# A change to a kernel

A Trainium2 kernel in raw Bass. Each change is traced through the code before it is run; then its result is given, and at the end why.

## The inputs

From the reference program:

~~~python
D_MODEL = 1024
BATCH = 1
SEQ = 1024
DEPTH = 1
CTX_LEN = 256
GRID_W = 64
EXPAND = 2
D_INNER = EXPAND * D_MODEL
D_FOURIER = D_INNER // 4
FOURIER_GROUP = 64
N_FOURIER_GROUPS = D_FOURIER // FOURIER_GROUP
D_SSD = D_INNER - D_FOURIER
SSD_HEAD_DIM = 64
N_SSD_HEADS = D_SSD // SSD_HEAD_DIM
N_BC_GROUPS = 4
HEADS_PER_GROUP = N_SSD_HEADS // N_BC_GROUPS
D_STATE = 128
CONV_K = 3
CONV_CH = D_SSD + 2 * N_BC_GROUPS * D_STATE
CHUNK = 128
D_PROJ = 2 * D_FOURIER + D_SSD + CONV_CH + 2 * N_SSD_HEADS
PROJ_SPLITS = (D_FOURIER, 2 * D_FOURIER, 2 * D_FOURIER + D_SSD, 2 * D_FOURIER + D_SSD + CONV_CH)
EPS = 1e-6
CHUNK_2 = 64
Q_BLOCK = 128
HEAD_DIM = 64
N_HEADS_FOX = 8
N_HEADS_DSA = 8
IDX_HEADS = 8
IDX_DIM = 64
TOPK_MAX = 256
ROPE_THETA = 10000.0
N_GROUPS = 4
EXPERTS_PER_GROUP = 8
N_EXPERTS = N_GROUPS * EXPERTS_PER_GROUP
TOP_K_INNER = 2
D_EXPERT = 512
W_FOX = N_HEADS_FOX * HEAD_DIM
W_DSA = N_HEADS_DSA * HEAD_DIM
_drawn_inputs = setup_inputs
def setup_inputs(seed=0):
    out = dict(first_inputs(seed))
    for name, value in second_inputs(seed + 1).items():
        if name != "x":
            out[name + "_2"] = value
    return out
def setup_inputs(seed=0):
    import zlib
    import numpy as np
    out = dict(_drawn_inputs(seed))
    spreads = {}
    factors = {'ctx': 8.0,
     'c_ctx': 8.0,
     'norm_w': 2.689,
     'conv_b': 5.427,
     'd_skip': 4.883,
     'ssd_norm_w': 3.558,
     'b_fourier': 8.0,
     'ada_b_2': 3.384,
     'norm1_g_2': 6.25,
     'norm2_g_2': 3.134,
     'b_gate_2': 8.0,
     'qn_fox_2': 8.0,
     'kn_fox_2': 8.0,
     'qn_dsa_2': 8.0,
     'kn_dsa_2': 8.0,
     'router_b_grp_2': 7.9,
     'router_b_exp_2': 8.0}
    for name, (base, spread) in spreads.items():
        noise = np.random.default_rng([zlib.crc32(name.encode()), seed]).standard_normal(out[name].shape)
        drawn = base * np.exp(spread * noise) if base else spread * noise
        out[name] = __import__('jax').numpy.asarray(drawn.astype(out[name].dtype))
    for name, factor in factors.items():
        out[name] = (out[name] * factor).astype(out[name].dtype)
    return out
~~~

## The kernel

This version passes the check below. Parts that the changes do not touch are left out, as marked.

~~~python
import numpy as np
import concourse.bass as bass
from concourse import mybir
from contextlib import ExitStack
F32, R32, I32 = mybir.dt.float32, mybir.dt.float32r, mybir.dt.int32
U32 = mybir.dt.uint32
ALU, ACT, AX = mybir.AluOpType, mybir.ActivationFunctionType, mybir.AxisListType
D, SEQ, CTX, P, KD = 1024, 1024, 256, 128, 8
NT, NC = SEQ // P, CTX // P
TOK = SEQ + CTX
DF, DS, NBC, NST = 512, 1536, 4, 128
NH, HP, HG = 24, 64, 6
CONV, GRID_H, GRID_W = 2560, 16, 64
# ... lines 14 to 19 stand in the diff
TOPK, NAH, HD = 256, 8, 64
DONE = -3e38
NE, NG, EG, DE = 32, 4, 8, 512
SPILLS = 2 * SEQ // P
SLOT_TILES = NE + SPILLS
# ... lines 25 to 30 left out
        self.sem, self.unit, self.n = sem, unit, 0
    def up(self):
        self.n += 1
        return self.sem, self.unit
    def at(self, k):
        assert k > 0
        return self.sem, k * self.unit
# ... lines 38 to 42 left out
        self.pe, self.dve, self.act, self.pool, self.sp = nc.tensor, nc.vector, nc.scalar, nc.gpsimd, nc.sync
        self.retired, self.clears = [], 0
        self.arrived, self.cleared = nc.alloc_semaphore("stage_left"), nc.alloc_semaphore("semaphores_cleared")
        self.bank = ctx.enter_context(nc.psum_tensor("banks", [P, 8, 512], F32))
# ... lines 47 to 56 left out
class Stage:
    def __init__(self, core, until=None):
        self.core, self.stack, self.signals = core, ExitStack(), []
        self.until = until or (core.pe, core.dve, core.act, core.pool, core.sp)
    def sb(self, name, shape, dt=F32, **where):
        return self.stack.enter_context(self.core.nc.sbuf_tensor(name, shape, dt, **where))
    def both(self, name, shape, **where):
        with self.core.nc.sbuf_tensor(name + "_raw", shape, F32, **where) as raw:
            pass
        return raw, self.stack.enter_context(self.core.nc.sbuf_tensor(name, shape, R32, **where))
    def sem(self, name, unit=1):
        s = self.core.nc.alloc_semaphore(name)
        self.signals.append(Signal(s, unit))
        return self.signals[-1]
    def dma(self, name):
        return self.sem(name, 16)
    def pair(self, name):
        return [self.dma(f"{name}{b}") for b in range(2)]
# ... lines 75 to 78 left out
        core = self.core
# ... lines 80 to 85 left out
def row(ap):
    return ap.partition_broadcast(P)
def over(ap, axis, n):
    a = ap.unsqueeze(axis)
    shape = list(a.shape)
    shape[axis] = n
    return a.to_broadcast(shape)
def heads(ap):
    return ap.rearrange("p (h d) -> p h d", d=HP)
# ... lines 95 to 100 left out
        last = pe.matmul(out, a, b, start=start and n == 0, stop=stop and n == len(pairs) - 1)
# ... lines 102 to 106 left out
        last = pe.transpose(o, a, ident)
    return last
def constants():
    k = np.arange(P)
    mats = np.stack([k[:, None] == k, k[:, None] <= k, k[:, None] >= k, k[:, None] > k, k[:, None] < k,
# ... lines 112 to 114 left out
    scale = 1.0 / np.sqrt(SEQ * 64.0)
# ... lines 116 to 131 left out
    t = {"mats": s.sb("mats", [P, 6, P]), "eps": s.sb("eps", [P, 1]), "zero": s.sb("zero", [P, 1]), "dt": s.sb("dt", [P, NT + NC, 2 * NH]),
         "logits": s.sb("logits", [P, NT, 36]), "weight": s.sb("weight", [P, 2, NT]), "slot": s.sb("slot", [P, 2, NT], I32),
         "slot_weight": s.sb("slot_weight", [P, SLOT_TILES]),
         "expert": s.sb("expert", [P, SPILLS], I32), "live": s.sb("live", [P, 1], I32), "ids": s.sb("ids", [P, SLOT_TILES], I32)}
# ... lines 136 to 141 left out
class Ring:
    PIECES = 8
    def __init__(self, core, s, dram):
        self.core, self.dram = core, dram
        self.raw = [s.sb(f"w_raw{b}", [P, KD, 256]) for b in range(3)]
        self.raw_in = [s.dma(f"w_raw_in{b}") for b in range(3)]
    def load(self, p, free=None):
        sp, g = self.core.sp, p - self.PIECES
# ... lines 150 to 153 left out
        else:
            col = 0 if g == 0 else COL_XBC + 256 * (g - 1) if g < 11 else 256 if g == 11 else COL_Z + 256 * (g - 12)
# ... lines 156 to 159 left out
def front(core, dram, tables, cs, taps, ring, hh, hl, split_first):
    pe, dve, act, pool, sp = core.pe, core.dve, core.act, core.pool, core.sp
    mats, eps = tables["mats"], tables["eps"][:, 0:1]
    with Stage(core, (dve, act, pool, sp)) as s:
# ... lines 164 to 171 left out
        summed, lined, cols_turned, flat_turned, cols_out, moded = (s.sem("n_" + k) for k in (
# ... lines 173 to 293 left out
class Splits:
    def __init__(self, core, s, ring):
        self.core, self.ring = core, ring
        self.all = s.sb("w1", [P, 2, 2, KD, 256], R32)
        self.w = [[self.all[:, b, k] for k in range(2)] for b in range(2)]
        self.halves, self.parted, self.summed = s.sem("w1_high_done"), s.sem("w1_split"), s.sem("xbc_summed")
        self.last_split = s.sem("z_last_split")
    def part(self, g):
        pool, ring, p = self.core.pool, self.ring, self.ring.PIECES + g
        pool.wait_ge(*ring.here(p))
        if g >= 2:
            pool.wait_ge(*self.summed.at(2 * g - 2))
        split_on_pool(self.core, self.w[g % 2][0], self.w[g % 2][1], ring.raw[p % 3][:], self.halves).then_inc(*self.parted.up())
def project_channels(core, dram, tables, taps, ring, splits, hh, hl, ready):
    pe, dve, act, pool, sp = core.pe, core.dve, core.act, core.pool, core.sp
    ident = tables["mats"][:, C_ID, :]
    w, parted, summed = splits.w, splits.parted, splits.summed
    tap = lambda c, j: taps[:, NCT * j + c:NCT * j + c + 1]
    CONVS = range(2, 2 + NCT)
    with Stage(core, (dve, act, pool, sp)) as s:
# ... lines 314 to 325 left out
        def part(n, half, n0, m):
            g, s_, out = n // 2, n % 2, core.bank[:, 3 * (n % 2) + half, 0:m]
            for k in range(KD):
                if (n0, k) in ready:
                    pe.wait_ge(*ready.pop((n0, k)))
                last = products(pe, out, three(*(a[:, k, 128 * s_:128 * s_ + 128] for a in w[g % 2]), *(a[:, k, n0:n0 + m] for a in (hh, hl))),
                                start=k == 0, stop=k == KD - 1)
            return last
# ... lines 334 to 362 left out
        def scalar_u(n):
            s_, i = n % 2, n // 2 // 11
# ... lines 365 to 370 left out
        def scalar(c):
            s_, n = c % 2, c + 2
# ... lines 373 to 382 left out
        def scalar_silu(c):
            s_ = c % 2
# ... lines 385 to 391 left out
        def vector(c):
            s_ = c % 2
# ... lines 394 to 436 left out
def project_tokens(core, dram, tables, cs, ring, splits, hh, hl, banks_free):
    pe, dve, act, pool, sp = core.pe, core.dve, core.act, core.pool, core.sp
    win = dram["w_in"].rearrange("(k p) n -> p k n", p=P)
    with Stage(core) as s:
# ... lines 441 to 447 left out
        bias, out = (s.sb(f"mod_{k}", [1, 512]) for k in ("bias", "out"))
        raw_in, high_done, parted = s.pair("zw_raw_in"), s.sem("zw_high_done"), s.sem("zw_split")
        aw_in, b_in, stored_mod = s.pair("mod_w_in"), s.dma("mod_bias_in"), s.dma("mod_stored")
        weighed, mod_summed, added = s.sem("mod_weighed"), s.sem("mod_summed"), s.sem("mod_added")
        summed, gated, stored = s.sem("z_summed"), s.sem("z_silu_done"), [s.dma(f"z_stored{n}") for n in range(4)]
        wd_in, wd_high, wd_split = s.dma("wd_in"), s.sem("wd_high_done"), s.sem("wd_split")
        dt_summed, dt_out, dt_turned, dt_done = (s.sem("dt_" + k) for k in ("summed", "out", "turned", "done"))
        def sync(i):
            for b in range(2):
                sp.wait_ge(*(parted.at(2 * (i - 2) + b + 1) if i >= 2 else (splits.parted.at(13), splits.last_split.at(2))[b]))
                col = COL_Z + 512 * i + 256 * b
# ... lines 459 to 527 left out
        def time_steps():
# ... lines 529 to 542 left out
            turns(pe, [(core.bank[:, 7, 2 * NH * m:2 * NH * m + 2 * NH], dtT[:, P * m:P * m + P]) for m in range(NT + NC)],
                  tables["mats"][0:2 * NH, C_ID, 0:2 * NH]).then_inc(*dt_turned.up())
# ... lines 545 to 572 left out
class Transforms:
    def __init__(self, core, s, dram, tables, t, Xs, xds, H, HB):
        self.core, self.dram, self.tables, self.t, self.Xs, self.xds, self.H, self.HB = core, dram, tables, t, Xs, xds, H, HB
# ... lines 576 to 586 left out
        self.sums = shared[0:NH, :, :].rearrange("p a (b w n) -> p (a b) w n", b=2, w=2)
# ... lines 588 to 590 left out
        self.groups_in, self.big_in, self.u_in, self.w_in = s.dma("f_groups_in"), s.dma("f_CS_in"), [s.dma(f"f_u_in{c}") for c in range(4)], s.dma("f_w_in")
        self.nought, self.folded, self.mixed, self.cos_copied, self.sin_copied = (s.sem("f_" + k) for k in (
            "nought", "folded", "mixed", "cos_copied", "sin_copied"))
        self.mid_mixed, self.mid_copied, self.f_summed, self.A_out, self.out, self.edges_out = (s.sem("f_" + k) for k in (
            "mid_mixed", "mid_copied", "summed", "A_out", "mT_done", "edges_out"))
        self.z_in, self.closed, self.biased, self.gated, self.stored = s.pair("f_z_in"), s.sem("f_closed"), s.sem("f_biased"), s.sem("f_gated"), s.pair("f_stored")
        self.bias, self.an = s.sb("s_bias", [P, 2 * NH]), s.sb("s_an", [P, 2 * NH])
# ... lines 598 to 603 stand in the diff
        state = lambda k: HB[:, k, :]
        self.steps = [(9, 1, self.back[:], self.back[:]), (8, 1, self.back[:], state(NT - 1)), (8, 0, H[:], H[:]), (9, 0, H[:], H[:])]
        self.steps += [(k, 1, state(k), state(k - 1)) for k in range(NT - 1, 0, -1)]
    def load(self):
        sp, dram = self.core.sp, self.dram
        sp.dma_start(self.bias[:], row(dram["dt_bias"].rearrange("a h -> (a h)"))).then_inc(*self.rows_in.up())
        sp.dma_start(self.an[:], row(dram["a_log"].rearrange("a h -> (a h)"))).then_inc(*self.rows_in.up())
# ... lines 611 to 617 left out
    def load_weights(self):
        sp, dram = self.core.sp, self.dram
        sp.wait_ge(*self.folded.at(12))
        sp.dma_start(self.wf, dram["w_fourier"].rearrange("(k p) n -> p k n", p=P)).then_inc(*self.w_in.up())
        sp.dma_start(self.bf, row(dram["b_fourier"])).then_inc(*self.w_in.up())
    def fold(self, c):
# ... lines 624 to 628 left out
        dve.tensor_tensor(self.odd[:, c, 1:half], u[:, c, 1:half], mirror, ALU.subtract).then_inc(*self.folded.up())
    def mix_groups(self, c):
        pe, bank = self.core.pe, self.core.bank
# ... lines 632 to 636 left out
    def copy_groups(self, t):
        act, dve, bank = self.core.act, self.core.dve, self.core.bank
        act.activation(self.AC[:, t, 0, :], bank[:, 2 * t, :], ACT.Copy).then_inc(*self.cos_copied.up())
        dve.tensor_copy(self.AC[:, t, 1, :], bank[:, 2 * t + 1, :]).then_inc(*self.sin_copied.up())
    def mid(self):
        pe, act, bank, half = self.core.pe, self.core.act, self.core.bank, self.half
# ... lines 643 to 647 left out
        act.activation(self.A_mid[:], bank[0:1, 0, :], ACT.Copy).then_inc(*self.mid_copied.up())
    def mix_tokens(self, j):
        pe, bank, half = self.core.pe, self.core.bank, self.half
# ... lines 651 to 662 left out
        act, bank, b = self.core.act, self.core.bank, 1 + 2 * (j % 2)
# ... lines 664 to 669 left out
    def mirror_tokens(self, j):
        dve, bank, half, A = self.core.dve, self.core.bank, self.half, self.A[j % 2]
# ... lines 672 to 676 left out
        dve.tensor_tensor(self.mT[:, j, SEQ - 1:half:-1], A[:, 1:half], sines[:, 1:half], ALU.subtract).then_inc(*self.out.up())
        if j == 3:
            dve.tensor_copy(self.mT[:, :, half:half + 1], bank[:, 0, 0:4].unsqueeze(2)).then_inc(*self.edges_out.up())
    def load_z(self, t):
        sp = self.core.sp
        if t == 0:
            sp.wait_ge(*self.sums_stored.at(1))
        if t >= 2:
            sp.wait_ge(*self.gated.at(t - 1))
        sp.dma_start(self.z[t % 2], self.dram["z"][P * t:P * t + P, 0:DF]).then_inc(*self.z_in[t % 2].up())
    def close(self, t):
        pe, bank = self.core.pe, self.core.bank
# ... lines 689 to 708 left out
    def time_steps(self):
        act, dve, vec, sca, p, q, n = self.core.act, self.core.dve, self.vec, self.sca, self.p, self.q, NT + NC
        act.wait_ge(*self.rows_in.at(2))
        act.activation(self.an[:], self.an[:], ACT.Exp).then_inc(*sca.up())
        dve.wait_ge(*self.rows_in.at(2))
        dve.tensor_tensor(p[:], self.tables["dt"][:], over(self.bias[:], 1, n), ALU.add).then_inc(*vec.up())
# ... lines 715 to 719 left out
        act.activation(q[:], q[:], ACT.Exp).then_inc(*sca.up())
        act.wait_ge(*sca.at(2))
        act.activation(q[:], q[:], ACT.Ln, bias=1.0).then_inc(*sca.up())
    def steps_and_sums(self):
        pe, act, dve, sp, vec, n, bank, mats, a = (self.core.pe, self.core.act, self.core.dve, self.core.sp, self.vec, NT + NC, self.core.bank,
                                                   self.tables["mats"], self.a)
        dve.wait_ge(*self.sca.at(3))
# ... lines 727 to 732 stand in the diff
        for j, c in enumerate((C_LE, C_GE, C_ONE)):
            last = pe.matmul(bank[:, 5 + j, 0:480], mats[:, c, :], a[:].rearrange("p t h -> p (t h)"), start=True, stop=True)
        last.then_inc(*self.cum_summed.up())
        pe.wait_ge(*self.mid_copied.at(1))
        for c in range(NT):
            for w, m in enumerate((C_LE, C_GE)):
                last = pe.matmul(bank[0:NH, c // 2, 256 * (c % 2) + P * w:256 * (c % 2) + P * w + P], a[:, c, NH * w:NH * w + NH],
                                 mats[:, m, :], start=True, stop=True)
        last.then_inc(*self.cum_summed.up())
        act.wait_ge(*self.cum_summed.at(2))
        act.activation(self.sums.rearrange("p c w n -> p (c w n)"), bank[0:NH, 0:4, :].rearrange("p b n -> p (b n)"), ACT.Copy).then_inc(*self.sums_copied.up())
        sp.wait_ge(*self.sums_copied.at(1))
        sp.dma_start(self.dram["cumT"].rearrange("c w (h n) -> h c w n", n=P), self.sums).then_inc(*self.sums_stored.up())
    def decays(self):
        act, dve, vec, sca, t, p, q, bank = self.core.act, self.core.dve, self.vec, self.sca, self.t, self.p, self.q, self.core.bank
        act.wait_ge(*self.cum_summed.at(1))
        dve.wait_ge(*self.cum_summed.at(1))
        for half in range(2):
            cols = slice(NH * half, NH * half + NH)
            cum = bank[:, 5 + half, 0:480].rearrange("p (t h) -> p t h", h=2 * NH)[:, :, cols]
            tot = bank[:, 7, 0:480].rearrange("p (t h) -> p t h", h=2 * NH)[:, :, cols]
            act.activation(t["ec"][:, :, cols], cum, ACT.Exp).then_inc(*sca.up())
            act.activation(t["et"][:, :, cols], tot, ACT.Exp).then_inc(*sca.up())
            dve.wait_ge(*sca.now())
            dve.tensor_copy(p[:, :, cols], cum).then_inc(*vec.up())
            dve.wait_ge(*vec.now())
            dve.tensor_tensor(q[:, :, cols], tot, p[:, :, cols], ALU.subtract).then_inc(*vec.up())
            act.wait_ge(*vec.now())
# ... lines 761 to 768 stand in the diff
        if k >= 2:
            sp.wait_ge(*self.b_summed.at(k - 1))
        sp.dma_start(self.Xs[k % 2][:], self.dram["xtok"][P * tile:P * tile + P, 0:DS + NBC * NST]).then_inc(*self.X_in[k % 2].up())
    def weigh(self, k):
        dve, (tile, way, _, _) = self.core.dve, self.steps[k]
        dve.wait_ge(*self.X_in[k % 2].at(k // 2 + 1))
        if k >= 2:
            dve.wait_ge(*self.b_summed.at(k - 1))
        dve.tensor_tensor(heads(self.xds[k % 2][:]), heads(self.Xs[k % 2][:, 0:DS]), over(self.t["dec"][:, tile, NH * way:NH * way + NH], 2, HP),
                          ALU.mult).then_inc(*self.weighed.up())
    def sum_states(self, k):
        pe, X, xd = self.core.pe, self.Xs[k % 2], self.xds[k % 2]
        pe.wait_ge(*self.weighed.at(k + 1))
# ... lines 782 to 786 left out
    def step(self, k):
# ... lines 788 to 792 left out
        dve.tensor_tensor(heads(new), heads(old), over(self.t["et"][:, tile, NH * way:NH * way + NH], 2, HP), ALU.mult).then_inc(*self.decayed.up())
# ... lines 794 to 796 left out
    def run(self):
        pe, act, dve, pool = self.core.pe, self.core.act, self.core.dve, self.core.pool
        pool.memset(self.back[:], 0.0).then_inc(*self.zeroed.up())
        pool.memset(self.H[:], 0.0).then_inc(*self.zeroed.up())
# ... lines 801 to 814 left out
        for n in range(11):
# ... lines 816 to 827 left out
            else:
                self.gate(n - 3)
                if n - 1 < NT:
                    self.load_z(n - 1)
def state_space(core, dram, tables):
    pe, dve, act, pool, sp = core.pe, core.dve, core.act, core.pool, core.sp
# ... lines 834 to 840 stand in the diff
        with Stage(core) as before:
            transforms = Transforms(core, before, dram, tables, t, Xs, xds, H, HB)
            core.clear_retired()
            transforms.run()
# ... lines 845 to 875 stand in the diff
                sp.wait_ge(*summed.at(4 * c - 4))
            sp.dma_start(xb[b][:], dram["xbcT"].rearrange("(t p) n -> p t n", p=P)[:, DS // P:, at]).then_inc(*xb_in[b].up())
# ... lines 878 to 884 stand in the diff
                sp.wait_ge(*z_used.at(c))
            sp.dma_start(zt[:], dram["z"][P * c:P * c + P, DF:DF + DS]).then_inc(*z_in.up())
        def tensor_pairs(c):
            if c:
                pe.wait_ge(*cb_done.at(c))
            pe.wait_ge(*xb_in[c % 2].at(c // 2 + 1))
            for g in range(NBC):
                last = pe.matmul(core.bank[:, 0, 128 * g:128 * g + 128], xb[c % 2][:, g, :], xb[c % 2][:, NBC + g, :], start=True, stop=True)
            last.then_inc(*cb_summed.up())
        def vector_pairs(c):
            dve.wait_ge(*cb_summed.at(c + 1))
            if c >= 2:
                dve.wait_ge(*M_done.at(4 * c - 4))
            for w in range(2):
# ... lines 899 to 934 stand in the diff
            pe.wait_ge(*xb_in[b].at(c // 2 + 1))
            if n >= 2:
# ... lines 937 to 981 stand in the diff
        def tensor_step(n):
            c, g = n // NBC, n % NBC
# ... lines 984 to 995 stand in the diff
        def gate(c):
            dve.wait_ge(*z_in.at(c + 1))
            dve.wait_ge(*gathered.at(4 * c + 4))
            dve.tensor_tensor(yts[c % 2][:], yts[c % 2][:], zt[:], ALU.mult).then_inc(*z_used.up())
        def roots(c):
# ... lines 1001 to 1003 left out
            for g in range(NBC):
                act.activation(sq[:], yts[c % 2][:, 384 * g:384 * g + 384], ACT.Square, accum_out=ss[:, g:g + 1]).then_inc(*squared.up())
                act.wait_ge(*squared.now())
            act.activation(sd[:], ss[:], ACT.Sqrt, bias=tables["eps"][:, 0:1], scale=1.0 / 384).then_inc(*rooted.up())
        def norm(c):
            yt = yts[c % 2]
# ... lines 1010 to 1012 left out
            for g in range(NBC):
                y = yt[:, 384 * g:384 * g + 384]
                last = dve.scalar_tensor_tensor(out=y, in0=y, scalar=rs[:, g:g + 1], in1=nw[:, 384 * g:384 * g + 384], op0=ALU.mult, op1=ALU.mult)
            last.then_inc(*gated.up())
# ... lines 1017 to 1040 stand in the diff
                if c + 1 < NT:
                    load_chunk(c + 1)
                if c < NT:
                    load_z(c)
            if g == 1 and c + 1 < NT:
                tensor_pairs(c + 1)
            if g == 2 and c:
# ... lines 1048 to 1055 stand in the diff
class Norm:
    def __init__(self, core, s, name, vec, rooted, sq=None):
        self.core, self.vec, self.rooted = core, vec, rooted
        self.sq = sq or s.sb(name + "_sq", [P, D])
        self.ss, self.sd, self.rs = (s.sb(f"{name}_{k}", [P, 1]) for k in ("ss", "sd", "rs"))
    def rstd(self, x, eps):
        dve, act, vec, rooted = self.core.dve, self.core.act, self.vec, self.rooted
        dve.wait_ge(*vec.now())
        dve.tensor_tensor_reduce(out=self.sq[:], in0=x, in1=x, scale=1.0 / D, scalar=0.0, op0=ALU.mult,
                                 op1=ALU.add, accum_out=self.ss[:]).then_inc(*vec.up())
        act.wait_ge(*vec.now())
        act.activation(self.sd[:], self.ss[:], ACT.Sqrt, bias=eps).then_inc(*rooted.up())
# ... lines 1068 to 1070 left out
def close_first(core, dram, tables, hh, hl, hl_raw, rows, spare, look_ahead, ahead, second):
    pe, dve, act, pool, sp = core.pe, core.dve, core.act, core.pool, core.sp
    ident = tables["mats"][:, C_ID, :]
    eps = tables["eps"][:, 0:1]
    with Stage(core) as s:
# ... lines 1076 to 1082 left out
        w_high, w_split, gate_in, rows_in = s.sem("c_w_high"), s.sem("c_w_split"), s.dma("c_gate_in"), s.dma("c_rows_in")
        mix_in, x_in, turned, m_high, m_low = s.pair("c_mix_in"), s.pair("c_x_in"), s.sem("c_turned"), s.sem("c_m_high"), s.sem("c_m_low")
        quarter, gated, added, vec, rooted = (s.sem("c_" + k) for k in ("quarter_summed", "gated", "added", "vec", "rooted"))
        x1_done, h_done, x1_stored = s.sem("c_x1_done"), s.sem("c_h_done"), s.dma("x1_stored")
# ... lines 1087 to 1096 left out
        def split_weights(p, k):
            act.wait_ge(*w_in[p][k // 2].at(1))
            act.activation(wh[p][:, k, :], raw[p][:, k, :], ACT.Copy).then_inc(*w_high.up())
            dve.wait_ge(*w_high.at(KD * p + k + 1))
            dve.tensor_tensor(wl[p][:, k, :], raw[p][:, k, :], wh[p][:, k, :].bitcast(F32), ALU.subtract).then_inc(*w_split.up())
# ... lines 1102 to 1226 left out
def angles(core, s, dram, tables, vec, gains):
    dve, act, pool, sp = core.dve, core.act, core.pool, core.sp
    inv, posi, pos = s.sb("h_inv", [P, 32]), s.sb("h_posi", [P, NT], I32), s.sb("h_pos", [P, NT])
    cos, sin, ang, red, kk = (s.sb("h_" + k, [P, NT, 32]) for k in ("cos", "sin", "ang", "red", "kk"))
    rows_in, angles_done, scaled = s.dma("h_rows_in"), s.sem("h_angles_done"), s.sem("h_gains_done")
    sp.dma_start(inv[:], row(dram["rope_inv"])).then_inc(*rows_in.up())
    with core.nc.allow_non_contiguous_dma(reason="one position a partition"):
# ... lines 1234 to 1267 left out
        self.core = core
        flat, at, self.score = flat2(rows[:]), 0, {}
# ... lines 1270 to 1278 left out
        self.found, self.equal, self.masked, self.masks_in = s.sem("i_found"), s.sem("i_equal_marked"), s.sem("i_masked"), s.dma("i_masks_kept_in")
# ... lines 1280 to 1315 left out
        e, before = (a[:, 0:L] for a in tiles[2 * (k % 2):2 * (k % 2) + 2])
# ... lines 1317 to 1339 left out
        self.core, self.hh, self.hl, self.raw, self.raw_in = core, hh, hl, raw, raw_in
# ... lines 1341 to 1343 left out
        self.high_done, self.low_done, self.summed = s.sem("p_w_high_done"), s.sem("p_w_low_done"), s.sem("p_summed")
# ... lines 1345 to 1351 left out
        sp, n = self.core.sp, 2 * i + half
# ... lines 1353 to 1355 left out
        for at, m in self.chunks[i][1]:
# ... lines 1357 to 1380 left out
        last = products(pe, self.core.bank[:, u % 4, 0:n], [p for k in ks for p in three(
            *(a[:, k, P * m:P * m + P] for a in (self.hh, self.hl)), *(a[:, k, 0:n] for a in self.w[i % 2]))], start=ks[0] == 0, stop=ks[-1] == KD - 1)
        if ks[-1] == KD - 1:
            last.then_inc(*self.summed.up())
def project_second(core, dram, tables, second, chosen, ahead):
    pe, dve, act, pool, sp = core.pe, core.dve, core.act, core.pool, core.sp
    ident, eps = tables["mats"][:, C_ID, :], tables["eps"][:, 0:1]
    with Stage(core) as s:
        o = [s.sb(f"p_o{b}", [P, 512]) for b in range(3)]
        chunks, units, width, summed, bank_read = second.chunks, second.units, second.width, second.summed, second.bank_read
# ... lines 1391 to 1547 left out
        with Stage(core) as sh:
            sq = sh.sb("p_sq", [P, 512])
            part = [[sh.sb(f"p_t_{k}{b}", [P, 4, P], R32) for k in ("high", "low")] for b in range(2)]
# ... lines 1551 to 1693 left out
        self.core, self.s, self.dram = core, s, dram
# ... lines 1695 to 1701 left out
        self.bias = self.s.sb("m_bg", [P, 2 * D], side="right")
# ... lines 1703 to 1728 left out
        pool, dram, b, two = self.core.pool, self.dram, c % 2, slice(2 * c, 2 * c + 2)
# ... lines 1730 to 1742 left out
def attend(core, dram, tables, chosen, ahead):
    pe, dve, act, pool, sp = core.pe, core.dve, core.act, core.pool, core.sp
    ident = tables["mats"][:, C_ID, :]
    with Stage(core) as s:
# ... lines 1747 to 1756 left out
        vec, values_in, keys_in = s.sem("a_vec"), s.pair("a_values_in"), s.dma("a_keys_in")
        fox_in, q_in = ahead.fox_in, s.pair("a_q_in")
        scored, exped, scaled = (s.sem("a_" + k) for k in ("scored", "exped", "scaled"))
        turned, copied, summed, closed, stored = *(s.sem("a_" + k) for k in ("turned", "copied", "summed", "closed")), s.pair("a_stored")
# ... lines 1761 to 1845 left out
        def normed(i):
# ... lines 1847 to 1849 left out
            both = prob[b][:, :, 0:L]
# ... lines 1851 to 1911 left out
        N = len(pairs)
# ... lines 1913 to 1931 left out
def merge(core, dram, tables, look_ahead, ahead):
    pe, dve, act, pool, sp = core.pe, core.dve, core.act, core.pool, core.sp
    ident, eps = tables["mats"][:, C_ID, :], tables["eps"][:, 0:1]
    with Stage(core) as s:
# ... lines 1936 to 1947 left out
        vec, rooted, biased, gates_done = (s.sem("m_" + k) for k in ("vec", "rooted", "biased", "gates_done"))
# ... lines 1949 to 1951 left out
        projected, gated, merged, closed, scaled, x2_done, h_done, routed, logits_done = (s.sem(f"m_{k}") for k in (
# ... lines 1953 to 1956 left out
        weights = lambda k: dram[k].rearrange("(k p) n -> p k n", p=P)
# ... lines 1958 to 2127 left out
def route(core, dram, tables, rows, look_ahead, here, slot_there, weighed):
    pe, dve, act, pool, sp = core.pe, core.dve, core.act, core.pool, core.sp
    with Stage(core) as s:
        new = lambda name, *shape: s.sb("r_" + name, [P, *shape])
        vec, exped, counted = s.sem("r_vec"), s.sem("r_exped"), s.sem("r_counted")
# ... lines 2133 to 2149 left out
        E = [new(f"E{j}", NT, NE) for j in range(2)]
# ... lines 2151 to 2181 left out
        of, mats = (lambda n: w32[:, 0:n, :].rearrange("p t n -> p (t n)")), tables["mats"]
# ... lines 2183 to 2247 left out
        self.core, self.s, self.dram = core, s, dram
        self.order = [(0, 0), (0, 1)] + [piece for m in range(1, FIXED) for piece in ((m, 0), (m, 1), (m - 1, 2))] + [(FIXED - 1, 2)]
        self.order += [(m, j) for m in range(FIXED, SLOT_TILES) for j in range(3)]
        self.at = {piece: n for n, piece in enumerate(self.order)}
        self.raw, self.raw_in, self.high, self.low = [], [s.dma(f"e_raw_in{b}") for b in range(RAWS)], [], []
        self.high_done, self.low_done = s.sem("e_high_done"), s.sem("e_low_done")
        self.summed = [s.sem(f"e_w{k}_summed") for k in (1, 3, 2)]
# ... lines 2255 to 2263 left out
        sp, p = self.core.sp, self.at[m, j]
# ... lines 2265 to 2284 left out
def experts(core, dram, tables, weights, y, g, gate_row, weighed):
    pe, dve, act, pool, sp = core.pe, core.dve, core.act, core.pool, core.sp
    ident = tables["mats"][:, C_ID, :]
    with Stage(core) as s:
# ... lines 2289 to 2321 left out
        def up(m, j):
            pe.wait_ge(*weights.low_done.at(weights.at[m, j] + 1))
            pe.wait_ge(*x_low.at(2 * m + 2))
            if m:
                pe.wait_ge(*(acted, gated)[j].at(m))
            wh, wl = weights.parts(m, j)
            pairs = [pair for k in range(KD) for pair in three(xh[:, k, :], xl[:, k, :], wh[:, k, :], wl[:, k, :])]
            last = products(pe, core.bank[:, j, :], pairs)
            last.then_inc(*(first, third)[j].up())
# ... lines 2331 to 2390 left out
        def gather(m):
            b = m % 2
            if m >= 2:
                pool.wait_ge(*x_turned.at(2 * m - 2))
            else:
                pool.wait_ge(*x_cleared.at(2))
            pool.indirect_dma_start(out=x[b][:], out_offset=None, in_=dram["h2"], in_offset=bass.IndirectOffsetOnAxis(
                ap=ids[:, m:m + 1].bitcast(U32), axis=0), bounds_check=SEQ - 1, oob_is_err=False).then_inc(*x_in[b].up())
# ... lines 2399 to 2500 left out
def second_block(core, dram, tables):
    pool, act, sp = core.pool, core.act, core.sp
    with Stage(core) as s:
# ... lines 2504 to 2514 left out
        weights, weighed = Weights(core, s, dram), s.sem("e_slots_weighed")
# ... lines 2516 to 2525 left out
        dram[name] = nc.dram_tensor(name, shape, F32).ap()
    with ExitStack() as ctx:
        core = Core(nc, ctx)
# ... lines 2529 to 2537 left out
    arrays, dram = {}, {}
# ... lines 2539 to 2543 left out
        dram[name] = nc.dram_tensor("in_" + name, a.shape, mybir.dt.from_np(a.dtype), kind="ExternalInput").ap()
# ... lines 2545 to 2548 left out
~~~

## The check

Each version is built for the chip and then run in the instruction-level simulator with its race detector on. The run must end, and the outputs must be finite and agree with the reference within bounds. A version can fail by a data race, a semaphore race, a deadlock, NaN or inf, wrong values, a read of memory that it has not written, or a refusal by the build. The simulator fills memory that was never written with NaN and refuses most reads of bytes that still belong to an earlier tile.

## Change 1, to the kernel above

~~~diff
--- before.py
+++ after.py
@@ -14,6 +14,7 @@
 NCT = CONV // P
 COL_Z, COL_XBC, COL_DT = 512, 2560, 5120
 EPS, FAR = 1e-6, -1e30
+TINY, HUGE = 1e-37, 3e38
 C_ID, C_LE, C_GE, C_GT, C_LT, C_ONE = range(6)
 COLS2 = 4816
 C_FQ, C_FK, C_FV, C_FL, C_DQ, C_DK, C_DV, C_IQ, C_IK, C_IW, C_GF = 0, 512, 1024, 1536, 1544, 2056, 2120, 2184, 2696, 2760, 2768
@@ -598,6 +599,7 @@
         self.p, self.q, self.a = (s.sb("s_" + k, [P, n, 2 * NH]) for k in "pqa")
         self.rows_in, self.vec, self.sca, self.cum_summed = s.dma("s_rows_in"), s.sem("s_vec"), s.sem("s_sca"), s.sem("s_cum_summed")
         self.sums_copied, self.sums_stored, self.tables_done = s.sem("s_sums_copied"), s.dma("s_sums_stored"), s.sem("s_tables_done")
+        self.logged = s.sem("s_steps_logged")
         self.back = s.sb("s_Hback", [P, DS])
         self.X_in, self.weighed, self.b_summed, self.decayed, self.stepped, self.zeroed = s.pair("b_X_in"), *(s.sem("b_" + k) for k in (
             "weighed", "summed", "decayed", "stepped", "zeroed"))
@@ -727,6 +729,9 @@
         dve.scalar_tensor_tensor(out=self.t["dt"][:], in0=self.p[:], scalar=0.0, in1=self.q[:], op0=ALU.max, op1=ALU.add).then_inc(*vec.up())
         dve.wait_ge(*vec.at(4))
         dve.scalar_tensor_tensor(out=a[:], in0=self.t["dt"][:], scalar=-1.0, in1=over(self.an[:], 1, n), op0=ALU.mult, op1=ALU.mult).then_inc(*vec.up())
+        dve.tensor_scalar(self.t["off"][:], self.t["dt"][:, 0:NT, :], TINY, None, ALU.max).then_inc(*vec.up())
+        act.wait_ge(*vec.at(6))
+        act.activation(self.t["off"][:], self.t["off"][:], ACT.Ln).then_inc(*self.logged.up())
         pe.wait_ge(*vec.at(5))
         pe.wait_ge(*self.sin_copied.at(4))
         pe.wait_ge(*self.cos_copied.at(4))
@@ -761,8 +766,8 @@
             act.activation(q[:, :, cols], q[:, :, cols], ACT.Exp).then_inc(*sca.up())
             dve.wait_ge(*sca.now())
             dve.tensor_tensor(t["dec"][:, :, cols], q[:, :, cols], t["dt"][:, :, cols], ALU.mult).then_inc(*vec.up())
-        dve.tensor_tensor(t["gap"][:], p[:, 0:NT, 0:NH], p[:, 0:NT, NH:2 * NH], ALU.subtract).then_inc(*vec.up())
-        dve.tensor_scalar(t["back"][:], p[:, 0:NT, NH:2 * NH], -1.0, None, ALU.mult).then_inc(*self.tables_done.up())
+        dve.wait_ge(*self.logged.at(1))
+        dve.tensor_tensor(t["off"][:], t["off"][:], p[:, 0:NT, :], ALU.subtract).then_inc(*self.tables_done.up())
         dve.wait_ge(*vec.now())
     def load_X(self, k):
         sp, tile = self.core.sp, self.steps[k][0]
@@ -834,7 +839,7 @@
     mats = tables["mats"]
     with Stage(core) as s:
         t = {k: s.sb("s_" + k, [P, NT + NC, 2 * NH]) for k in ("dt", "ec", "dec", "et")}
-        t.update({k: s.sb("s_" + k, [P, NT, NH]) for k in ("gap", "back")})
+        t["off"] = s.sb("s_off", [P, NT, 2 * NH])
         Xs = [s.sb(f"s_X{b}", [P, DS + NBC * NST]) for b in range(2)]
         xds = [s.sb(f"s_xd{b}", [P, DS]) for b in range(2)]
         H, HB = s.sb("s_H", [P, DS]), s.sb("s_HB", [P, NT, DS])
@@ -845,31 +850,30 @@
         core.wait_for_cleared()
         xb = [s.sb(f"s_xb{b}", [P, 2 * NBC, P]) for b in range(2)]
         cbs = [s.sb(f"s_cb{b}", [P, 2, NBC, P]) for b in range(2)]
-        sums = [s.sb(f"s_sums{b}", [P, 2, HG, P]) for b in range(2)]
-        xfs = [[s.sb(f"s_xf{b}{w}", [P, DS]) for w in range(2)] for b in range(2)]
-        E = [s.sb(f"s_E{b}", [P, HG, P]) for b in range(2)]
-        M = [[s.sb(f"s_M{b}{w}", [P, HG, P]) for w in range(2)] for b in range(2)]
+        sums = [s.sb(f"s_sums{b}", [P, 2, HG, P]) for b in range(3)]
+        M = [s.sb(f"s_M{b}", [P, 2, HG, P]) for b in range(3)]
         yts = [s.sb(f"s_y{b}", [P, DS]) for b in range(2)]
-        y2 = [s.sb(f"s_y2{w}", [P, 384]) for w in range(2)]
+        y2 = [[s.sb(f"s_y2{b}{w}", [P, 384]) for w in range(2)] for b in range(2)]
         sq, skip, nw = s.sb("s_sq", [P, 384]), s.sb("s_skip", [P, NH]), s.sb("s_nw", [P, DS])
         zt = s.sb("s_z", [P, DS])
         ss, sd, rs = (s.sb(f"s_{k}", [P, NBC]) for k in ("ss", "sd", "rs"))
         rows_in, xb_in, X_in, z_in, stored = s.dma("s_norm_rows_in"), s.pair("s_xb_in"), s.pair("s_X_in"), s.dma("s_z_in"), s.pair("s_mix_stored")
-        sums_in = s.pair("s_sums_in")
+        sums_in = [s.dma(f"s_sums_in{b}") for b in range(3)]
         cb_summed, cb_done = s.sem("cb_summed"), s.sem("cb_done")
-        diffed, E_done, M_done, timed_done, off_summed, scaled, summed, gathered = (s.sem("s_" + k) for k in (
-            "diffed", "E_done", "M_done", "timed", "y_off_summed", "y_off_scaled", "y_summed", "y_gathered"))
+        exped, M_done, off_summed, scaled, summed, gathered = (s.sem("s_" + k) for k in (
+            "exped", "M_done", "y_off_summed", "y_off_scaled", "y_summed", "y_gathered"))
         skipped, weighed, stepping, stepped = (s.sem("s_" + k) for k in ("skipped", "weighed", "H_summed", "H_stepped"))
         vec, z_used, squared, rooted, gated = (s.sem("s_" + k) for k in ("gate_vec", "z_used", "squared", "rooted", "gated"))
         MASK = (mats[:, C_LE, :], mats[:, C_GE, :])
-        N = NBC * NT
+        N, STEPS = NBC * NT, NBC * (NT - 1)
         col = lambda k, c, a, n=1: t[k][:, c, a:a + n]
+        part = lambda n: slice(384 * (n % NBC), 384 * (n % NBC) + 384)
         def load_sums(n):
             c, g = n // NBC, n % NBC
-            if n >= 2:
-                sp.wait_ge(*diffed.at(n - 1))
-            sp.dma_start(sums[n % 2][:].rearrange("p w h n -> p w (h n)"),
-                         row(dram["cumT"][c, :, HG * P * g:HG * P * g + HG * P])).then_inc(*sums_in[n % 2].up())
+            if n >= 3:
+                sp.wait_ge(*exped.at(n - 2))
+            sp.dma_start(sums[n % 3][:].rearrange("p w h n -> p w (h n)"),
+                         row(dram["cumT"][c, :, HG * P * g:HG * P * g + HG * P])).then_inc(*sums_in[n % 3].up())
         def load_chunk(c):
             b, at = c % 2, slice(P * c, P * c + P)
             if c >= 2:
@@ -878,7 +882,6 @@
             if c >= 2:
                 sp.wait_ge(*stepping.at(4 * c - 4))
                 sp.wait_ge(*skipped.at(c - 1))
-                sp.wait_ge(*timed_done.at(2 * c - 2))
             sp.dma_start(Xs[b][:], dram["xtok"][at, 0:DS + NBC * NST]).then_inc(*X_in[b].up())
         def load_z(c):
             if c:
@@ -899,36 +902,23 @@
                 last = dve.tensor_tensor(cbs[c % 2][:, w, :, :], core.bank[:, 0, :].rearrange("p (g n) -> p g n", g=NBC),
                                          over(MASK[w], 1, NBC), ALU.mult)
             last.then_inc(*cb_done.up())
-        def differences(n):
-            c, g = n // NBC, n % NBC
-            dve.wait_ge(*sums_in[n % 2].at(n // 2 + 1))
-            if n >= 2:
-                dve.wait_ge(*M_done.at(n - 1))
-            for h in range(HG):
-                last = dve.scalar_tensor_tensor(out=E[n % 2][:, h, :], in0=sums[n % 2][:, 0, h, :], scalar=col("gap", c, HG * g + h),
-                                                in1=sums[n % 2][:, 1, h, :], op0=ALU.subtract, op1=ALU.min)
-            last.then_inc(*diffed.up())
         def exponents(n):
             c, g = n // NBC, n % NBC
-            act.wait_ge(*diffed.at(n + 1))
-            for h in range(HG):
-                last = act.activation(E[n % 2][:, h, :], E[n % 2][:, h, :], ACT.Exp, bias=col("back", c, HG * g + h))
-            last.then_inc(*E_done.up())
+            act.wait_ge(*sums_in[n % 3].at(n // 3 + 1))
+            if n >= 3:
+                act.wait_ge(*summed.at(n - 2))
+            for w in range(2):
+                for h in range(HG):
+                    last = act.activation(M[n % 3][:, w, h, :], sums[n % 3][:, w, h, :], ACT.Exp, bias=col("off", c, NH * w + HG * g + h))
+            last.then_inc(*exped.up())
         def weights(n):
             c, g = n // NBC, n % NBC
-            dve.wait_ge(*E_done.at(n + 1))
+            dve.wait_ge(*exped.at(n + 1))
             dve.wait_ge(*cb_done.at(c + 1))
-            if n >= 2:
-                dve.wait_ge(*summed.at(n - 1))
             for w in range(2):
-                last = dve.tensor_tensor(M[n % 2][w][:], E[n % 2][:], over(cbs[c % 2][:, w, g, :], 1, HG), ALU.mult)
+                last = dve.scalar_tensor_tensor(out=M[n % 3][:, w, :, :], in0=M[n % 3][:, w, :, :], scalar=HUGE, in1=over(cbs[c % 2][:, w, g, :], 1, HG),
+                                                op0=ALU.min, op1=ALU.mult)
             last.then_inc(*M_done.up())
-        def timed(w, c):
-            b = c % 2
-            dve.wait_ge(*X_in[b].at(c // 2 + 1))
-            if c >= 2:
-                dve.wait_ge(*summed.at(4 * c - 4))
-            dve.tensor_tensor(heads(xfs[b][w][:]), heads(Xs[b][:, 0:DS]), over(col("dt", c, NH * w, NH), 2, HP), ALU.mult).then_inc(*timed_done.up())
         def from_states(n):
             c, g, y0 = n // NBC, n % NBC, 2 + 3 * (n % 2)
             b = c % 2
@@ -937,45 +927,44 @@
                 pe.wait_ge(*scaled.at(n - 1))
             if c:
                 pe.wait_ge(*stepped.at(n - 3))
-            pe.matmul(core.bank[:, y0 + 1, 0:384], xb[b][:, NBC + g, :], H[:, 384 * g:384 * g + 384], start=True, stop=True)
-            pe.matmul(core.bank[:, y0 + 2, 0:384], xb[b][:, NBC + g, :], HB[:, c, 384 * g:384 * g + 384], start=True, stop=True).then_inc(*off_summed.up())
+            pe.matmul(core.bank[:, y0 + 1, 0:384], xb[b][:, NBC + g, :], H[:, part(n)], start=True, stop=True)
+            pe.matmul(core.bank[:, y0 + 2, 0:384], xb[b][:, NBC + g, :], HB[:, c, part(n)], start=True, stop=True).then_inc(*off_summed.up())
         def scale(n):
             c, g, y0 = n // NBC, n % NBC, 2 + 3 * (n % 2)
-            act.wait_ge(*off_summed.at(n + 1))
-            if n:
-                act.wait_ge(*summed.at(n))
+            dve.wait_ge(*off_summed.at(n + 1))
+            if n >= 2:
+                dve.wait_ge(*summed.at(n - 1))
             for w in range(2):
-                for h in range(HG):
-                    at = slice(HP * h, HP * h + HP)
-                    last = act.activation(y2[w][:, at], core.bank[:, y0 + 1 + w, at], ACT.Copy, scale=col("ec", c, NH * w + HG * g + h))
+                last = dve.tensor_tensor(heads(y2[n % 2][w][:]), heads(core.bank[:, y0 + 1 + w, 0:384]), over(col("ec", c, NH * w + HG * g, HG), 2, HP), ALU.mult)
             last.then_inc(*scaled.up())
         def within_chunk(n):
             c, g, y0 = n // NBC, n % NBC, 2 + 3 * (n % 2)
             pe.wait_ge(*M_done.at(n + 1))
-            pe.wait_ge(*timed_done.at(2 * c + 2))
+            pe.wait_ge(*X_in[c % 2].at(c // 2 + 1))
             if n >= 2:
                 pe.wait_ge(*gathered.at(n - 1))
             for h in range(HG):
                 c0 = HP * (HG * g + h)
                 for w in range(2):
-                    pe.matmul(core.bank[:, y0, HP * h:HP * h + HP], M[n % 2][w][:, h, :], xfs[c % 2][w][:, c0:c0 + HP], start=h == 0 and w == 0, stop=False)
+                    pe.matmul(core.bank[:, y0, HP * h:HP * h + HP], M[n % 3][:, w, h, :], Xs[c % 2][:, c0:c0 + HP], start=h == 0 and w == 0, stop=False)
         def both(n):
             pe.wait_ge(*scaled.at(n + 1))
             for w in range(2):
-                last = pe.matmul(core.bank[:, 2 + 3 * (n % 2), 0:384], mats[:, C_ID, :], y2[w][:], start=False, stop=w == 1)
+                last = pe.matmul(core.bank[:, 2 + 3 * (n % 2), 0:384], mats[:, C_ID, :], y2[n % 2][w][:], start=False, stop=w == 1)
             last.then_inc(*summed.up())
         def gather(n):
             c, g, y0 = n // NBC, n % NBC, 2 + 3 * (n % 2)
-            y = yts[c % 2][:, 384 * g:384 * g + 384]
+            y = yts[c % 2][:, part(n)]
             dve.wait_ge(*summed.at(n + 1))
             dve.wait_ge(*skipped.at(c + 1))
             dve.tensor_tensor(y, y, core.bank[:, y0, 0:384], ALU.add).then_inc(*gathered.up())
         def skip_and_weigh(c):
             b = c % 2
             pool.wait_ge(*X_in[b].at(c // 2 + 1))
-            if c >= 2:
-                pool.wait_ge(*stepping.at(4 * c - 4))
-            pool.tensor_tensor(heads(xds[b][:]), heads(Xs[b][:, 0:DS]), over(col("dec", c, 0, NH), 2, HP), ALU.mult).then_inc(*weighed.up())
+            if c < NT - 1:
+                if c >= 2:
+                    pool.wait_ge(*stepping.at(4 * c - 4))
+                pool.tensor_tensor(heads(xds[b][:]), heads(Xs[b][:, 0:DS]), over(col("dec", c, 0, NH), 2, HP), ALU.mult).then_inc(*weighed.up())
             if c >= 2:
                 pool.wait_ge(*stored[b].at(c // 2))
             pool.tensor_tensor(heads(yts[b][:]), heads(Xs[b][:, 0:DS]), over(skip[:], 2, HP), ALU.mult).then_inc(*skipped.up())
@@ -984,12 +973,13 @@
             pe.wait_ge(*weighed.at(c + 1))
             if n:
                 pe.wait_ge(*stepped.at(n))
-            pe.matmul(core.bank[:, 1, 0:384], Xs[c % 2][:, DS + NST * g:DS + NST * g + NST], xds[c % 2][:, 384 * g:384 * g + 384],
+            pe.matmul(core.bank[:, 1, 0:384], Xs[c % 2][:, DS + NST * g:DS + NST * g + NST], xds[c % 2][:, part(n)],
                       start=True, stop=True).then_inc(*stepping.up())
         def vector_step(n):
             c, g = n // NBC, n % NBC
-            state = H[:, 384 * g:384 * g + 384]
+            state = H[:, part(n)]
             dve.wait_ge(*stepping.at(n + 1))
+            dve.wait_ge(*off_summed.at(n + 1))
             dve.tensor_tensor(heads(state), heads(state), over(col("et", c, HG * g, HG), 2, HP), ALU.mult).then_inc(*vec.up())
             dve.wait_ge(*vec.now())
             dve.tensor_tensor(state, state, core.bank[:, 1, 0:384], ALU.add).then_inc(*stepped.up())
@@ -1017,24 +1007,35 @@
         def store(c):
             act.wait_ge(*gated.at(c + 1))
             act.dma_start(dram["mix"][P * c:P * c + P, DF:DF + DS], yts[c % 2][:]).then_inc(*stored[c % 2].up())
-        load_chunk(0), load_sums(0), load_sums(1)
+        load_sums(0), load_chunk(0), load_sums(1)
         sp.dma_start(skip[:], row(dram["d_skip"])).then_inc(*rows_in.up())
         sp.dma_start(nw[:], row(dram["ssd_norm_w"])).then_inc(*rows_in.up())
-        load_chunk(1), load_z(0)
+        load_sums(2), load_chunk(1), load_z(0)
         pool.wait_ge(*rows_in.at(2))
         dve.wait_ge(*rows_in.at(2))
-        tensor_pairs(0), skip_and_weigh(0), skip_and_weigh(1)
-        differences(0), exponents(0), differences(1), exponents(1), timed(0, 0), timed(1, 0), vector_pairs(0), weights(0)
+        tensor_pairs(0), from_states(0), skip_and_weigh(0), skip_and_weigh(1)
+        exponents(0), exponents(1), vector_pairs(0), scale(0), weights(0)
         for n in range(N + 1):
             c, g = n // NBC, n % NBC
-            if n:
-                gather(n - 1), vector_step(n - 1)
             if n < N:
-                from_states(n), scale(n), within_chunk(n), tensor_step(n), both(n)
+                within_chunk(n)
+                if n + 1 < N:
+                    from_states(n + 1)
+                if n < STEPS:
+                    tensor_step(n)
+                both(n)
+            if n + 2 < N:
+                exponents(n + 2)
+            if n + 3 < N:
+                load_sums(n + 3)
             if n + 1 < N:
                 weights(n + 1)
-            if n + 2 < N:
-                load_sums(n + 2), differences(n + 2), exponents(n + 2)
+            if n:
+                gather(n - 1)
+                if n - 1 < STEPS:
+                    vector_step(n - 1)
+            if n + 1 < N:
+                scale(n + 1)
             if g == 0 and c:
                 gate(c - 1), roots(c - 1)
             if g == 1 and c:
@@ -1048,8 +1049,6 @@
                 norm(c - 1), store(c - 1)
                 if c + 1 < NT:
                     skip_and_weigh(c + 1)
-            if g >= 2 and c + 1 < NT:
-                timed(g - 2, c + 1)
             if g == 2 and c + 1 < NT:
                 vector_pairs(c + 1)
         norm(NT - 1), store(NT - 1)
~~~

### Trace

1. The diff in order.
   - Constants: `TINY, HUGE` are added.
   - Transforms: semaphore `logged` is added. `steps_and_sums` adds a DVE max into `off` and an ACT Ln over it.
   - `decays`: `gap` and `back` give way to `off -= p`.
   - Allocations: `off` [P,8,48] replaces two [P,8,24] tables. `sums` and `M` become three slots, `y2` two pairs, and `xfs` and `E` go.
   - Semaphores: `sums_in` becomes three; `diffed`, `E_done` and `timed_done` go; `exped` comes.
   - `load_chunk` loses its `timed_done` wait.
   - `differences` and `timed` go. `exponents` writes M from `sums` on ACT, and `weights` clamps and multiplies in place on DVE.
   - `scale` moves from ACT to DVE. `within_chunk` reads `Xs`. Weighing and state steps stop before chunk 7. `vector_step` gains an `off_summed` wait.
   - The prologue and loop are reordered.

2. Algebra. The old exponent was min(s0 - (p0 - p1), s1) - p1 = min(s0 - p0, s1 - p1), times X·dt. The new one is s_w - p_w + ln dt_w for each w, on plain X. Inside mask w (C_LE for 0, C_GE for 1) s_w - p_w is the nonpositive member, so exp gives decay·dt. `off[:, c, NH*w + HG*g + h]` matches the column layout of `p` and `dt`. A dt below 1e-37 becomes 1e-37, which changes nothing visible. The values agree.

3. Outside the mask the exponent can be positive. Can exp reach inf, and inf times 0 give NaN? The old `min` prevented growth; now M can hold inf after ACT. `scalar=HUGE ... op0=ALU.min, op1=ALU.mult` turns inf into 3e38, below FLT_MAX, and 3e38 × 0 = 0. PE reads M only after `M_done`, so inf reaches no sum. An intermediate inf does remain in SBUF; the stated check asks for finite outputs. This stays a residual risk.

4. Table chain. `dt` is vec 4 and DVE waits for it; `a` is 5, `off` is 6. PE still waits at 5 and DVE is strict FIFO. ACT waits 6, then Ln raises `logged` to 1. Later `vec` waits in `decays` use `now()`, so the shift by one is absorbed. Final subtract: `dve.wait_ge(*self.logged.at(1))` covers Ln, and each half's `p` copy was awaited by `vec.now()`. `tables_done` still ends at 1. Could ACT's new wait close a cycle through `cos_copied.at(4)`? vec 6 needs only `sca.at(3)` and DVE; the old ACT wait on `cum_summed.at(2)` in the same function already required those copies earlier on ACT. No cycle.

5. Space in bytes per partition: sums +6144, xfs -24576, E -6144, M +6144, y2 +3072. Net -15360; `off` is equal to what it replaces.

6. `sums` ring. `load_sums(3)` waits `exped.at(1)`, so exponents(0) is done; `load_sums(31)` waits 29, exponents(28), the same slot 1. Reads wait `sums_in[n % 3].at(n // 3 + 1)`: n=31 waits 11 on slot 1, which receives 1,4,…,31, eleven loads. One semaphore serves one slot, and the next load follows the reader, as the Trainium skill's DMA page asks of in-flight buffers.

7. `M` ring. exponents(3) waits `summed.at(1)`, so both(0), issued after within_chunk(0)'s reads. PE matmuls complete in program order by the tensor engine page. For n=31 it is 29, both(28). DVE waits `exped.at(n + 1)` before its in-place pass, and PE waits `M_done.at(n + 1)`. Every handover has a wait.

8. `Xs` is now read by PE in within_chunk. Does the removed `timed_done` wait expose it? load_chunk(c) waits `summed.at(4 * c - 4)` and `stepping.at(4 * c - 4)`. For c=2 both are 4: both(3) and tensor_step(3), each after within_chunk(3) on PE. For c=7 it is 24, i.e. n=23, the last of chunk 5. Pool's reads are covered by `skipped.at(c - 1)`. The first read waits `X_in[c % 2].at(c // 2 + 1)`. Protected.

9. PSUM. from_states(n+1) is issued in trip n and waits `scaled.at(n)`, so scale(n-1) has left banks 3,4 or 6,7 of that parity. within_chunk(n) waits `gathered.at(n-1)`, gather(n-2), same bank 2 or 5. tensor_step(n) waits `stepped.at(n)` for bank 1. from_states(0) and (1) touch 3,4 and 6,7 fresh. DVE scale reads 3,4 while PE fills 2: separate banks. In bank 2 the first matmul alone has start; both(n) accumulates without it, as a single group.

10. `y2[n % 2]`: scale(n) waits `summed.at(n - 1)`, so both(n-2) is done. One PSUM input and one SBUF input is legal for DVE.

11. State H. vector_step(n) overwrites group g; from_states(n) read it, and `off_summed.at(n + 1)` orders that. from_states(m) in the next chunk waits `stepped.at(m - 3)`, vector_step(m-4), same group. Last: m=31 waits 28, and STEPS = 28 supplies exactly 28. `weighed` reaches 7 and tensor_step(27) waits 7. skip_and_weigh(6) waits stepping 20. load_chunk(7) waits 24. All reachable.

12. Deadlock, trip 0. DVE: vector_pairs(0), scale(0) (off_summed 1, issued in the prologue), weights(0), weights(1), scale(1) (off_summed 2 from from_states(1)). PE: within 0, from_states(1), tensor_step(0), both(0).
   Trip n: PE's tensor_step(n) waits vector_step(n-1), which sits behind weights(n+1) on DVE. That needs exponents(n+1), issued in trip n-1, whose wait is summed n-1, both(n-2), already passed. gather(n-1) needs both(n-1), also passed. scale(n+1) needs from_states(n+1), ahead of tensor_step(n) on PE, and summed n.
   No ring.

13. Chunk edges. At trip 4c, DVE runs scale(4c+1) and then gate(c-1), after gather(4c-1). ACT's exponents(4c+2) precede roots(c-1), so weights(4c+2) is not held by it. At 4c+1 SP meets load_chunk(c+1), needing summed 4c and stepping 4c, then load_z(c), needing gate(c-1): all earlier work. vector_pairs(c+1) at 4c+2 precedes weights(4c+4) in trip 4c+3, as does tensor_pairs(c+1) at 4c+1. Trip 32 runs gather(31), no step, gate(7), roots(7). roots' first lines are left out, and the diff does not touch them.

14. `xb`: from_states(4c+4) now runs in trip 4c+3 and waits its own `xb_in`. Overwrite of chunk c-1's slot waits summed 4c, behind from_states(4c-1). `cbs` reuse waits `M_done.at(4 * c - 4)`, whose weights were the readers. Neither is open.

15. Weighing. No race, cycle or wrong index was found. The riskiest new access is PE's direct read of `Xs` without `timed_done`, closed by `sp.wait_ge(*stepping.at(4 * c - 4))` together with the `summed` wait. The remaining doubt is the transient inf in M, neutralised by the HUGE clamp before any product. The forecast is a pass.

Verdict before the run: it passes the check (chance of passing: 84 in 100).

### Result

The version produced NaN or inf.

~~~text
NonfiniteError: dt.float32@s_sums0_set+512:[[1536, 128], [1, 128]]_acted has 6200 nonfinite elements, 37.841796875%
~~~

## Trying a fix

Step 3 left this open as a transient inf. In slot 0 of `sums`, offset 512 is w=0, h=4; `ACT.Exp` produced 6200 nonfinite values there, before `HUGE` could act. The exponent needs its bound before ACT, without touching values inside the mask.

~~~diff
--- before.py
+++ after.py
@@ -15,5 +15,5 @@
 COL_Z, COL_XBC, COL_DT = 512, 2560, 5120
 EPS, FAR = 1e-6, -1e30
-TINY, HUGE = 1e-37, 3e38
+TINY, HUGE, TOP = 1e-37, 3e38, 80.0
 C_ID, C_LE, C_GE, C_GT, C_LT, C_ONE = range(6)
 COLS2 = 4816
@@ -769,4 +769,5 @@
         dve.wait_ge(*self.logged.at(1))
         dve.tensor_tensor(t["off"][:], t["off"][:], p[:, 0:NT, :], ALU.subtract).then_inc(*self.tables_done.up())
+        dve.wait_ge(*self.tables_done.at(1))
         dve.wait_ge(*vec.now())
     def load_X(self, k):
@@ -857,8 +858,9 @@
         sq, skip, nw = s.sb("s_sq", [P, 384]), s.sb("s_skip", [P, NH]), s.sb("s_nw", [P, DS])
         zt = s.sb("s_z", [P, DS])
+        t["cap"] = s.sb("s_cap", [P, NT, 2 * NH])
         ss, sd, rs = (s.sb(f"s_{k}", [P, NBC]) for k in ("ss", "sd", "rs"))
         rows_in, xb_in, X_in, z_in, stored = s.dma("s_norm_rows_in"), s.pair("s_xb_in"), s.pair("s_X_in"), s.dma("s_z_in"), s.pair("s_mix_stored")
         sums_in = [s.dma(f"s_sums_in{b}") for b in range(3)]
-        cb_summed, cb_done = s.sem("cb_summed"), s.sem("cb_done")
+        cb_summed, cb_done, capped = s.sem("cb_summed"), s.sem("cb_done"), s.sem("s_capped")
         exped, M_done, off_summed, scaled, summed, gathered = (s.sem("s_" + k) for k in (
             "exped", "M_done", "y_off_summed", "y_off_scaled", "y_summed", "y_gathered"))
@@ -903,7 +905,18 @@
                                          over(MASK[w], 1, NBC), ALU.mult)
             last.then_inc(*cb_done.up())
+        def caps():
+            dve.tensor_scalar(t["cap"][:], t["off"][:], -1.0, None, ALU.mult).then_inc(*capped.up())
+            dve.wait_ge(*capped.at(1))
+            dve.tensor_scalar(t["cap"][:], t["cap"][:], TOP, None, ALU.add).then_inc(*capped.up())
+            dve.wait_ge(*capped.at(2))
+        def bound(n):
+            c, g = n // NBC, n % NBC
+            dve.wait_ge(*sums_in[n % 3].at(n // 3 + 1))
+            for w in range(2):
+                last = dve.tensor_tensor(sums[n % 3][:, w, :, :], sums[n % 3][:, w, :, :], over(col("cap", c, NH * w + HG * g, HG), 2, P), ALU.min)
+            last.then_inc(*capped.up())
         def exponents(n):
             c, g = n // NBC, n % NBC
-            act.wait_ge(*sums_in[n % 3].at(n // 3 + 1))
+            act.wait_ge(*capped.at(n + 3))
             if n >= 3:
                 act.wait_ge(*summed.at(n - 2))
@@ -1015,5 +1028,5 @@
         dve.wait_ge(*rows_in.at(2))
         tensor_pairs(0), from_states(0), skip_and_weigh(0), skip_and_weigh(1)
-        exponents(0), exponents(1), vector_pairs(0), scale(0), weights(0)
+        caps(), bound(0), exponents(0), bound(1), exponents(1), vector_pairs(0), scale(0), weights(0)
         for n in range(N + 1):
             c, g = n // NBC, n % NBC
@@ -1026,5 +1039,5 @@
                 both(n)
             if n + 2 < N:
-                exponents(n + 2)
+                bound(n + 2), exponents(n + 2)
             if n + 3 < N:
                 load_sums(n + 3)
~~~

`sums` is cut at 80 - `off`, so ACT's exponent stays near 80 at most and exp near 5.5e34; the mask then gives zero. Inside the mask the minimum keeps `sums`. `capped` counts 2 for the table, then one per group, so n waits n + 3. The table takes 1536 of the 15360 bytes freed. One more semaphore, and accuracy or a race that the first stop hid, are the main risks. Chance of passing: 80 in 100.

The patched version passed the check.

The run confirms that bounding the exponent before ScalarE removes the nonfinite values; the patched version was not run on a chip. The patch cures the overflow and keeps the tables and rings of the change. It gives up the direct handover from load to ScalarE: a DVE pass now stands between. The `HUGE` minimum in `weights` is left redundant and could go. The added wait on `tables_done` was not tested alone.

## Why change 1 failed

The deciding rule is the check's "NaN or inf", listed apart from the demand for finite outputs; the run shows that it covers values on the way. Before the change, `op1=ALU.min` in `differences` kept the exponent nonpositive ahead of ScalarE.

On a chip, `min` with 3e38 and multiplication by a zero mask should give 0, by the code's arithmetic, so likely only the checker objects.

The trace in hindsight. Step 3 went wrong. It found the inf, then wrote "An intermediate inf does remain in SBUF; the stated check asks for finite outputs", and step 15 called it "neutralised by the HUGE clamp before any product". It assumed that only outputs are inspected, although the check also lists "NaN or inf" as a failure without limiting it to outputs. It also never asked how likely the overflow was with these inputs. `TINY, HUGE = 1e-37, 3e38` and the `ALU.min` in `weights` suggest that inf was expected from the exp. Step 2 had already written down the old form with its minimum.

The counts of steps 5, 6 and 11 hold: −15360 bytes, eleven loads on slot 1, 28 state steps. The patched version passed with the slots, the banks and the order of the existing calls as the trace had followed them; it added a DVE pass over `sums` ahead of each `exponents` call.

To carry over. When a change moves a clamp or mask from before an exp to after it, see whether the exp can overflow on the masked-out elements, and bound the exponent there if it can and the check looks at values on the way. A check that rejects nonfinite values on the way fails at the exp, whatever a later `min` does.
